# A change to a kernel

A Trainium2 kernel in raw Bass. Each change is traced through the code before it is run; then its result is given, and at the end why.

## The inputs

From the reference program:

~~~python
D_MODEL = 2048
BATCH = 1
SEQ = 256
DEPTH = 1
DEC_BATCH = 8
DEC_SEQ = 1
PAST_LEN = 1024
PAGE_SIZE = 128
N_HEADS = 8
HEAD_DIM = 64
V_DIM = 2 * HEAD_DIM
ATTN_QK = N_HEADS * 2 * HEAD_DIM
ATTN_WIDTH = N_HEADS * V_DIM
D_CONV = 1024
CONV_WIDTH = 3
D_FF = 5632
ROPE_THETA = 500000.0
ROT_DIM = HEAD_DIM // 4
Q_BLOCK = 128
LN_EPS = 1e-5
NEG_INF = -1e30
DEEPNORM_ALPHA = (2.0 * DEPTH) ** 0.25
DEEPNORM_BETA = (8.0 * DEPTH) ** -0.25
SPLIT_SIZES = (ATTN_QK, ATTN_QK, ATTN_WIDTH, D_CONV, D_CONV, D_CONV, D_MODEL, D_MODEL)
SPLIT_OFFSETS = [int(o) for o in np.cumsum(SPLIT_SIZES)[:-1]]
D_IN = int(sum(SPLIT_SIZES))
kernel_name = 'hybrid_diffattn_shortconv_macaron_deepnorm_step'
_drawn_inputs = setup_inputs
def setup_inputs(seed: int = 0) -> dict:
    key = jax.random.key(seed)
    ks = jax.random.split(key, 24)
    n_pages = PAST_LEN // PAGE_SIZE
    n_used = DEC_BATCH * n_pages
    n_pool = n_used + (n_used + 3) // 4
    def nrm(k, shape, scale):
        return jax.random.normal(k, shape, jnp.float32) * scale
    return {
        'x_prompt': nrm(ks[0], (BATCH, SEQ, D_MODEL), 1.0),
        'x_sample': nrm(ks[1], (DEC_BATCH, DEC_SEQ, D_MODEL), 1.0),
        'cache_k': nrm(ks[2], (DEPTH, n_pool, PAGE_SIZE, N_HEADS, V_DIM), 1.0),
        'cache_v': nrm(ks[3], (DEPTH, n_pool, PAGE_SIZE, N_HEADS, V_DIM), 1.0),
        'state_conv': nrm(ks[4], (DEPTH, DEC_BATCH, CONV_WIDTH - 1, D_CONV), 1.0),
        'page_table': jax.random.permutation(ks[5], n_pool)[:n_used].reshape(DEC_BATCH, n_pages).astype(jnp.int32),
        'ln_g': 1.0 + nrm(ks[6], (DEPTH, 3, D_MODEL), 0.02),
        'ln_b': nrm(ks[7], (DEPTH, 3, D_MODEL), 0.02),
        'ffn1_w_gate': nrm(ks[8], (DEPTH, D_MODEL, D_FF), D_MODEL ** -0.5),
        'ffn1_w_up': nrm(ks[9], (DEPTH, D_MODEL, D_FF), D_MODEL ** -0.5),
        'ffn1_w_down': nrm(ks[10], (DEPTH, D_FF, D_MODEL), D_FF ** -0.5 * DEEPNORM_BETA),
        'w_in': nrm(ks[11], (DEPTH, D_MODEL, D_IN), D_MODEL ** -0.5),
        'conv_w': nrm(ks[12], (DEPTH, CONV_WIDTH, D_CONV), CONV_WIDTH ** -0.5),
        'lambda_q1': nrm(ks[13], (DEPTH, HEAD_DIM), 0.1),
        'lambda_k1': nrm(ks[14], (DEPTH, HEAD_DIM), 0.1),
        'lambda_q2': nrm(ks[15], (DEPTH, HEAD_DIM), 0.1),
        'lambda_k2': nrm(ks[16], (DEPTH, HEAD_DIM), 0.1),
        'subln_g': 1.0 + nrm(ks[17], (DEPTH, V_DIM), 0.02),
        'w_attn_out': nrm(ks[18], (DEPTH, ATTN_WIDTH, D_MODEL), ATTN_WIDTH ** -0.5 * DEEPNORM_BETA),
        'w_conv_out': nrm(ks[19], (DEPTH, D_CONV, D_MODEL), D_CONV ** -0.5 * DEEPNORM_BETA),
        'w_o': nrm(ks[20], (DEPTH, D_MODEL, D_MODEL), D_MODEL ** -0.5 * DEEPNORM_BETA),
        'ffn2_w_gate': nrm(ks[21], (DEPTH, D_MODEL, D_FF), D_MODEL ** -0.5),
        'ffn2_w_up': nrm(ks[22], (DEPTH, D_MODEL, D_FF), D_MODEL ** -0.5),
        'ffn2_w_down': nrm(ks[23], (DEPTH, D_FF, D_MODEL), D_FF ** -0.5 * DEEPNORM_BETA),
    }
def setup_inputs(seed=0):
    import zlib
    import numpy as np
    out = dict(_drawn_inputs(seed))
    spreads = {}
    factors = {'lambda_q1': 7.841, 'lambda_k1': 8.0, 'lambda_q2': 7.725, 'lambda_k2': 8.0, 'subln_g': 8.0}
    for name, (base, spread) in spreads.items():
        noise = np.random.default_rng([zlib.crc32(name.encode()), seed]).standard_normal(out[name].shape)
        drawn = base * np.exp(spread * noise) if base else spread * noise
        out[name] = __import__('jax').numpy.asarray(drawn.astype(out[name].dtype))
    for name, factor in factors.items():
        out[name] = (out[name] * factor).astype(out[name].dtype)
    return out
~~~

## The kernel

This version passes the check below. Parts that the changes do not touch are left out, as marked.

~~~python
import itertools
from contextlib import ExitStack, contextmanager
import numpy as np
import concourse.bass as bass
from concourse import mybir
ALU = mybir.AluOpType
ACT = mybir.ActivationFunctionType
F32 = mybir.dt.float32
F32R = mybir.dt.float32r
I32 = mybir.dt.int32
AX = mybir.AxisListType.X
P = 128
D = 2048
T = 256
B = 8
N = T + B
F = 5632
HEADS, HD, VD = 8, 64, 128
DC = 1024
PAGE, PAGES = 128, 8
DT, FT, AT = D // P, F // P, DC // P
KC, MC = 2, 4
RING = 4
LEAD = 3
WARM = 9
WC = MC * P
ALPHA = 2.0 ** 0.25
# ... lines 28 to 40 stand in the diff
NEG = -1e30
ROT = 8
SLOTS = PAGES + 1
PT = 2
PAGE_SLOTS = 9
SEQS = 4
GROUPS = B // SEQS
HEAD_STATS = 22
LATE = DT - MC
# ... lines 50 to 56 left out
    def add(self, by=1):
# ... lines 58 to 84 left out
def program(nc, a, out):
    with ExitStack() as ctx:
# ... lines 87 to 98 left out
        TILE = N * 4
# ... lines 100 to 117 left out
        y_norm = shifted("y_norm", [P, DT, N], F32, x_at + DT * TILE)
# ... lines 119 to 122 left out
        ident = at("ident", [P, P])
        ones = at("ones", [P, P])
# ... lines 125 to 135 left out
        shift = at("shift", [P, N])
        mean_at = top
        mean = at("mean", [P, N])
        mean_sq = at("mean_sq", [P, N])
        rstd = at("rstd", [P, N])
# ... lines 141 to 151 left out
        EVEN, ODD, EARLY = RAW + 6, LATE // 2 * (RAW + 6) + 40, 3328
        NEXT, LOW, PAIR = RAW + 62, 640, 1296
# ... lines 154 to 158 left out
        def raw_tile(t, lo, cols):
            if t < LATE:
                first = 2 * PAIR + EARLY * lo + ODD * (t % 2) + EVEN * (t // 2)
            else:
                pair, k = divmod(t - LATE, KC)
                first = PAIR * pair + LOW * lo + NEXT * k
            return raw[:, first:first + cols]
        def early_columns(lo):
            first = 2 * PAIR + EARLY * lo
# ... lines 168 to 239 left out
        ps = ctx.enter_context(nc.psum_tensor("ps", [P, 8, 512], F32))
# ... lines 241 to 265 left out
        dve_step = sem("dve_step")
# ... lines 267 to 275 left out
        ln_mean = sem("ln_mean")
        ln_mean_sq = sem("ln_mean_sq")
        ln_inverse = sem("ln_inverse")
        ln_spread = sem("ln_spread")
        ln_centred = sem("ln_centred")
        pe_centred = sem("pe_centred")
        ln_spread_copied = sem("ln_spread_copied")
# ... lines 283 to 286 left out
        y_from_act = sem("y_from_act")
        y_from_dve = sem("y_from_dve")
        y_from_pool = sem("y_from_pool")
        ln_mean_copied = sem("ln_mean_copied")
# ... lines 291 to 358 left out
        y_stored = sem("y_stored")
# ... lines 360 to 384 left out
        SOFTMAX = [K_MULT[PAGES_K // 2 - 1] + 2, K_MULT[-1] + 2]
# ... lines 386 to 410 left out
        def _(sp):
            n = Count()
            def chunk(w, k0, col):
                sp.wait_ge(w_lo_ready, n.add())
                s = (n.n - 1) % RING
                src = w[k0 * P:(k0 + KC) * P, bass.ds(col, WC)].rearrange("(k p) n -> p k n", p=P)
                sp.dma_start(w_raw[:, s], src).then_inc(w_landed[s], 16)
            def x_pair(i):
                two = slice(KC * i, KC * (i + 1))
                sp.dma_start(y_norm[:, two], a["x_t"][:, two]).then_inc(x_in[i], 16)
# ... lines 421 to 454 left out
            def out_proj(w, chunks):
                with loop(sp, OUT_PAIRS, (n, 2 * chunks)) as i:
                    out_pair(w, chunks, i)
            def page_numbers(order, first, count):
                return nc.values_load_multi_w_load_instructions(
                    page_ids[0:1, order, first:first + count], engines=[mybir.EngineType.SP],
                    min_val=0, max_val=a["cache_k"].shape[1] - 1)[1]
            def page(cache, number, i):
                slot = i % PAGE_SLOTS
                sp.dma_start(kv_ring[:, slot], cache[0, bass.ds(number, 1)].rearrange("a k h e -> (a k) (h e)")
                             ).then_inc(kv_landed[slot], 16)
            numbers = {}
            def pages(x):
                for i, (_, kind, n_) in enumerate(PAGE_ORDER):
                    if PAGE_LOAD[i] != x:
                        continue
                    if i == 0:
                        sp.wait_ge(page_ids_in, 32)
                        sp.wait_ge(ln_mean, 1)
# ... lines 474 to 476 left out
                    if i >= PAGE_SLOTS:
                        _, was, m = PAGE_ORDER[i - PAGE_SLOTS]
                        if was == "k":
                            sp.wait_ge(k_free, m + 1)
                        else:
                            sp.wait_ge(v_free, m // SEQS + 1)
# ... lines 483 to 487 left out
                    pages((p - 2) * K_CH + c)
            x = 0
            for _, _, w, col, chunks in PANELS:
                for c in range(chunks):
                    chunk(a[w][0], KC * c, col)
                    pages(x)
                    x += 1
# ... lines 495 to 511 stand in the diff
        def _(pool):
            nc.gpsimd.memset(ones[:], 1.0).then_inc(made, 1)
            nc.gpsimd.memset(ident[:], 0.0).then_inc(made, 1)
            nc.gpsimd.memset(eps[:, 0:1], LN_EPS / ALPHA ** 2).then_inc(made, 1)
            nc.gpsimd.memset(eps[:, 1:2], LN_EPS).then_inc(made, 1)
            nc.gpsimd.memset(pick[:], 0.0).then_inc(made, 1)
            pool.wait_ge(made, 5)
            nc.gpsimd.affine_select(out=ident[:], in_=ident[:], compare_op=ALU.not_equal, fill=1.0, base=0,
                                    pattern=[[-1, P]], channel_multiplier=1).then_inc(made, 1)
            for g in range(GROUPS):
                for part in range(2):
                    if part == 1:
                        pool.wait_ge(made, 7 + 2 * g)
                    nc.gpsimd.affine_select(out=pick[:, g], in_=pick[:, g], compare_op=ALU.not_equal, fill=1.0,
                                            base=-(2 * g + part) * HEADS, pattern=[[-1, HEADS], [-P // SEQS, SEQS]],
# ... lines 527 to 536 left out
            def query(b):
                pool.dma_start(q_bcast[:, b % SEQS], q_scratch[b:b + 1].broadcast_to([P, DC])
                               ).then_inc(qb_landed[b % SEQS], 16)
            def gather_rotated(z):
                for half, c in itertools.product(range(2), range(2)):
                    first = c * HD + half * ROT
                    pool.dma_start(rot[c * HD:(c + 1) * HD, half], z[first:first + ROT, :, 0:T]).then_inc(rot_in, 16)
            def put_back(k, z):
                pool.wait_ge(roped, k)
                for half, c in itertools.product(range(2), range(2)):
                    first = c * HD + half * ROT
                    pool.dma_start(z[first:first + ROT, :, 0:T], rot[c * HD:(c + 1) * HD, half]).then_inc(rot_back, 16)
# ... lines 549 to 567 left out
            pool.wait_ge(ln_mean_copied, 1)
            for i in POOL_CENTRES:
                two = y[:, KC * i:KC * (i + 1)]
                nc.gpsimd.tensor_tensor(two, two, mean[:].rearrange("p (a n) -> p a n", a=1).broadcast_to([P, KC, N]),
                                        ALU.add).then_inc(ln_centred, 1)
            for t in POOL_SHIFTS:
                pool.wait_ge(ln_scaled, (NORMS - 1) * DT + KC * (t // KC + 1))
                nc.gpsimd.tensor_scalar(y_norm[:, t], y_norm[:, t], ln_g[:, NORMS - 1, t:t + 1], ln_b[:, NORMS - 1, t:t + 1],
                                        ALU.mult, ALU.add).then_inc(y_from_pool, 1)
        @block.tensor
        def _(pe):
# ... lines 579 to 592 left out
            def panel_chunk(banks, hi, lo, c, chunks, ready=None, first_bank=None, last_bank=None, by_tile=True):
                pe.wait_ge(w_lo_ready, n.add() + RING)
                s = (n.n - 1) % RING
                if c == 0 and ready is not None:
                    for k in range(KC):
                        pe.wait_ge(*ready(k))
                        for m in range(MC):
                            if k == 0:
                                bank_free(banks, m, first_bank, last_bank)
                            mm = products(banks, s, m, k, hi, lo, k, False)
                    mm.then_inc(w_used, 1)
# ... lines 604 to 606 left out
                if c < chunks - 1 or not by_tile:
                    for k, m in itertools.product(range(KC), range(MC)):
# ... lines 609 to 611 left out
                        mm = products(banks, s, m, k, hi, lo, c * KC + k, last)
                        if last and m < MC - 1:
                            mm.then_inc(tile_done, 1)
                    mm.then_inc(w_used, 1)
                    return
                for m in range(MC):
                    for k in range(KC):
                        kt = c * KC + k
                        mm = products(banks, s, m, k, hi, lo, kt, kt == chunks * KC - 1)
                    mm.then_inc(w_used if m == MC - 1 else tile_done, 1)
# ... lines 622 to 628 left out
            def side_by_side(hi, lo, chunks, ready):
# ... lines 630 to 642 left out
                for k in range(KC):
                    for s in range(1 - k, 2):
# ... lines 645 to 649 left out
                        for m in range(MC):
                            if k == 0:
                                bank_free(s, m, None, None)
                            mm = products(s, s, m, k, hi, lo, k, False)
                        if k == KC - 1:
                            mm.then_inc(w_used, 1)
                n.add()
                pe.wait_ge(*ready(2 * KC - 1))
                for k in range(KC):
# ... lines 659 to 662 left out
                    for m in range(MC):
                        mm = products(0, 2, m, k, hi, lo, KC + k, False)
                mm.then_inc(w_used, 1)
# ... lines 666 to 669 left out
            def panel_by_tile(banks, hi, lo, chunks):
# ... lines 671 to 676 left out
                for m in range(MC):
                    for c, s in zip((chunks - 2, chunks - 1), slots):
                        for k in range(KC):
                            kt = c * KC + k
                            mm = products(banks, s, m, k, hi, lo, kt, kt == chunks * KC - 1)
                        if m == MC - 1:
                            mm.then_inc(w_used, 1)
                        elif c == chunks - 1:
                            mm.then_inc(tile_done, 1)
# ... lines 686 to 694 left out
            def first_panels(k):
                for banks, c in itertools.product(range(2), range(K_CH)):
# ... lines 697 to 701 left out
                    for m in range(MC):
# ... lines 703 to 705 left out
                        for kk in range(KC):
# ... lines 707 to 711 left out
                            mm = nc.tensor.matmul(acc, wl, hi, start=False, stop=(kt == DT - 1))
                        if m == MC - 1:
                            mm.then_inc(w_used, 1)
                        elif c == K_CH - 1:
                            mm.then_inc(tile_done, 1)
# ... lines 717 to 734 left out
            def all_features(bank, x, start, stop):
                return nc.tensor.matmul(ps[:, bank, 0:N], ones[:], x, start=start, stop=stop)
            def by_block(bank, x, start, stop):
                for j in range(BLOCKS):
                    mm = nc.tensor.matmul(ps[QUARTER * j:QUARTER * (j + 1), bank, 0:BLOCK], ones[:, 0:QUARTER],
                                          x[:, BLOCK * j:BLOCK * (j + 1)], start=start, stop=stop, skip_group_check=True)
                return mm
            def out_and_norm(k, hi, lo, chunks, ready=None):
# ... lines 743 to 756 left out
                by_block(2, y_norm[:, DT - 2], True, False)
                all_features(0, one_sum[:], True, False)
                pe.wait_ge(out_of[1], uses[1](MC))
                by_block(1, y[:, DT - 1], False, True).then_inc(ln_sums, 1)
                pe.wait_ge(ln_partial, 2 * k)
                by_block(2, sq_sum[:], False, False)
                pe.wait_ge(ln_squared, 7 * k)
                by_block(2, y_norm[:, DT - 1], False, True).then_inc(ln_sums, 1)
                all_features(0, y[:, DT - 1], False, True).then_inc(ln_mean, 1)
# ... lines 766 to 776 stand in the diff
                        row = slice(QUARTER * j, QUARTER * j + 1)
# ... lines 778 to 792 stand in the diff
                                             z[:, t, j * P:(j + 1) * P], ident[:])
                mm.then_inc(turned, 1)
            def to_rows():
                nc.tensor.transpose(ps[0:ROWS, 4, 0:P], s_cols[:], ident[:]).then_inc(turned, 1)
            one = nc.const_aps.tensor(1.0, [P, P], F32)
            for _ in range(WARM):
                nc.tensor.matmul(ps[:, 2 * MC - 1, 0:P], one, one, start=True, stop=True)
            pe.sem_inc(w_used, RING)
# ... lines 801 to 804 left out
            def prompt_scores(h):
# ... lines 806 to 810 left out
                if h > NORMED[0][-1]:
                    pe.wait_ge(o_turned, sum(h > heads[-1] for heads in NORMED))
                    pe.wait_ge(o_new_ready, sum(x + new < HEAD[h] for x, new in zip(SOFTMAX, NEW_TOKEN)))
                for c in range(2):
                    q, k = z_q[c * HD:(c + 1) * HD, h], z_k[c * HD:(c + 1) * HD, h]
                    nc.tensor.matmul(ps[:, 4 + c, 0:P], q[:, 0:P], k[:, 0:P], start=True, stop=True)
                    mm = nc.tensor.matmul(ps[:, 4 + c, P:3 * P], q[:, P:T], k[:, 0:T], start=True, stop=True)
                mm.then_inc(sc_done, 1)
            def turn_attention(h):
                pe.wait_ge(at_ready, h + 1)
                for b in range(3):
                    mm = nc.tensor.transpose(ps[:, 4, b * P:(b + 1) * P], attn[:, b], ident[:])
                mm.then_inc(at_turned, 1)
# ... lines 824 to 829 left out
            def turn_out(i):
                pe.wait_ge(o_normed, i + 1)
                for k in range(len(NORMED[i]) * PT):
                    mm = nc.tensor.transpose(ps[:, 4 + k // 4, (k % 4) * P:(k % 4 + 1) * P],
                                             o_tok[:, k // PT, k % PT], ident[:])
                mm.then_inc(o_kept, 1)
            def page_values(step):
# ... lines 837 to 842 left out
                for half in (1, 0) if step == 0 else (0, 1):
                    if step == 0 and half == 0:
                        pe.wait_ge(o_new_ready, 1)
                    for k in range(SEQS):
                        at_page = PAD * (1 - g) + (k * SLOTS + j) * 2 * HEADS
                        rows = slice(k * P // SEQS, (k + 1) * P // SEQS)
                        mm = nc.tensor.matmul(ps[rows, 6 + half], s_flat[:, at_page:at_page + P // SEQS],
                                              kv_ring[:, slots[k], half * WC:(half + 1) * WC],
                                              start=(j == 0), stop=(j == PAGES - 1), skip_group_check=True)
                mm.then_inc(v_free, 1)
            def middle(x):
# ... lines 854 to 858 left out
                if x == LAMBDA_SUM:
                    pe.wait_ge(lam_prod_ready, 2)
                    nc.tensor.matmul(ps[:, 7, 0:2], ones[0:HD, :], lam_prod[:], start=True, stop=True).then_inc(lam_sum, 1)
# ... lines 862 to 879 left out
                for g in range(GROUPS):
                    turn, sums = SOFTMAX_BANKS[g]
                    if x == SOFTMAX[g] - 1:
# ... lines 883 to 885 left out
                        nc.tensor.transpose(ps[0:64, turn, 0:P], s_max[:], ident[:]).then_inc(ss_turned, 1)
                    if x == SOFTMAX[g] + 1:
                        pe.wait_ge(ss_diag, g + 1)
                        nc.tensor.matmul(ps[:, turn, 0:64], ones[0:64], s_diag[:], start=True, stop=True).then_inc(ss_bcast, 1)
                    if x == SOFTMAX[g] + 7:
                        pe.wait_ge(ss_sums, g + 1)
                        nc.tensor.matmul(ps[:, sums, 0:64], ones[:], s_max[:], start=True, stop=True).then_inc(ss_den, 1)
# ... lines 893 to 905 left out
                if x == BY_HEAD:
                    pe.wait_ge(sums_ready, 1)
                    for h in range(HEADS):
                        at_col = (h % MC) * (P - 1)
                        mm = nc.tensor.transpose(ps[:, 6 + h // MC, at_col:at_col + P], s_sums[:, h * VD:(h + 1) * VD], ident[:])
                    mm.then_inc(by_head, 1)
                if x == BY_HEAD + 3:
                    pe.wait_ge(os_square, 1)
                    nc.tensor.matmul(ps[:, 7, 0:B * HEADS], ones[:], o_sqs[:], start=True, stop=True).then_inc(os_sumsq, 1)
# ... lines 915 to 927 left out
        def _(sc):
# ... lines 929 to 948 left out
            def first_chunks():
                sc.wait_ge(x_in_first, 16)
                nc.scalar.activation(x_hi[:, 0], y_norm[:, 0], ACT.Copy).then_inc(x_hi_first, 1)
                for s in range(2):
                    sc.wait_ge(w_landed_first[s], 16)
                    nc.scalar.activation(w_hi[:, s, 0], w_raw[:, s, 0], ACT.Copy).then_inc(first_hi, 1)
                for s in range(2):
                    sc.wait_ge(w_landed[s], at_.landed[s].add(16))
                    n.add()
                    nc.scalar.activation(w_hi[:, s, 1], w_raw[:, s, 1], ACT.Copy).then_inc(w_hi_ready, 1)
                    if s == 0:
                        sc.wait_ge(x_in[0], 16)
                        nc.scalar.activation(x_hi[:, 1], y_norm[:, 1], ACT.Copy).then_inc(x_hi_ready, 1)
            def third_chunk():
                sc.wait_ge(w_landed_third, 16)
                nc.scalar.activation(w_hi[:, 2, 0], w_raw[:, 2, 0], ACT.Copy).then_inc(third_hi, 1)
                sc.wait_ge(w_landed[2], at_.landed[2].add(16))
                n.add()
                nc.scalar.activation(w_hi[:, 2, 1], w_raw[:, 2, 1], ACT.Copy).then_inc(w_hi_ready, 1)
            def hi_pair(k, i):
                if k == 0:
                    two = slice(KC * i, KC * (i + 1))
                    sc.wait_ge(x_in[i], 16)
                    nc.scalar.activation(x_hi[:, two], y_norm[:, two], ACT.Copy).then_inc(x_hi_ready, 1)
                    return
                for t in range(KC * i, KC * (i + 1)):
                    sc.wait_ge(ln_scaled, (k - 1) * DT + t + 1)
# ... lines 976 to 1000 left out
            def h_high(i, done):
                sc.wait_ge(*done)
                nc.scalar.activation(h_hi[:, bass.ds(i * MC, MC)], hid[:], ACT.Copy).then_inc(h_hi_ready, 1)
# ... lines 1004 to 1025 left out
            def square(tiles):
                nc.scalar.activation(y_norm[:, tiles], y[:, tiles], ACT.Square).then_inc(ln_squared, 1)
            def out_and_norm(k, chunks):
# ... lines 1029 to 1032 left out
                if k < NORMS:
                    nc.scalar.activation(early_columns(0), early_gb(k), ACT.Copy).then_inc(raw_hi_ready, 1)
# ... lines 1035 to 1042 left out
                square(slice(2 * MC, 3 * MC))
# ... lines 1044 to 1049 left out
                for m in range(MC):
                    sc.wait_ge(out_of[1], out_n[1](m + 1 - MC))
                    square(slice(DT - MC + m, DT - MC + m + 1))
                if k < NORMS:
                    split_hi(1)
                    nc.scalar.activation(late_columns(0), late_gb(k), ACT.Copy).then_inc(raw_hi_ready, 1)
                    raw_tiles(k, range(LATE, DT))
                    split_hi(1)
                    sc.wait_ge(ln_mean, k)
                    nc.scalar.activation(mean_sq[:], mean[:], ACT.Square).then_inc(ln_mean_sq, 1)
                    split_hi(1)
                    sc.wait_ge(ln_var, k)
                    nc.scalar.activation(rstd[:], sq_sum[:], ACT.Sqrt, bias=eps[:, 0:1]).then_inc(ln_std, 1)
# ... lines 1063 to 1071 left out
                                first_panel_out(0, ACT.Silu, first_gu[:, 0])
                            split_hi(1)
                    split_hi(1)
                    return
                sc.wait_ge(ln_sums, 2 * k - 1)
                by_row = slice(0, BLOCKS * QUARTER)
                nc.scalar.activation(mean_sq[by_row, 0:BLOCK], ps[by_row, 1, 0:BLOCK], ACT.Square, scale=1.0 / D).then_inc(ln_mean_sq, 1)
                sc.wait_ge(ln_var, k)
                nc.scalar.activation(rstd[by_row, 0:BLOCK], sq_sum[by_row, 0:BLOCK], ACT.Sqrt, bias=eps[by_row, 0:1]).then_inc(ln_std, 1)
                sc.wait_ge(ln_mean, k)
                nc.scalar.activation(mean[:], ps[:, 0, 0:N], ACT.Copy, scale=-1.0 / D).then_inc(ln_mean_copied, 1)
                sc.wait_ge(ln_spread, 2)
                nc.scalar.activation(shift[:].rearrange("p (j n) -> p j n", n=BLOCK), ps[:, 1 + MC:2 * MC, 0:BLOCK], ACT.Copy
                                     ).then_inc(ln_spread_copied, 1)
                for t in ACT_SHIFTS:
# ... lines 1087 to 1096 stand in the diff
                nc.scalar.activation(dst, ps[:, bank:bank + 2].rearrange("p b n -> p (b n)"), ACT.Copy).then_inc(tok_ready, 1)
            def sample_rows(dst):
                k = tokens.n = tokens.n + 1
                sc.wait_ge(turned, k)
                nc.scalar.activation(dst, ps[0:ROWS, 4, 0:P], ACT.Copy).then_inc(tok_ready, 1)
            tokens.n = 0
            for k in range(KC):
                sc.dma_start(y_norm[:, k], a["x_t"][:, k]).then_inc(x_in_first if k == 0 else x_in[0], 16)
# ... lines 1105 to 1111 left out
            def prompt_exp(h):
                sc.wait_ge(sc_max, h + 1)
                for part in range(2):
                    for c in range(2):
                        blocks = prob[:, c, 0:1] if part == 0 else prob[:, c, 1:3]
                        i = 2 * part + c
                        nc.scalar.activation(blocks, blocks, ACT.Exp, bias=stats[:, h, 4 + i:5 + i],
                                             accum_out=stats[:, h, 8 + i:9 + i]).then_inc(sc_exp, 1)
            def attention_turned(h):
                sc.wait_ge(at_turned, h + 1)
                nc.scalar.activation(attn_t[:], ps[:, 4, 0:3 * P].rearrange("p (b q) -> p b q", b=3),
                                     ACT.Copy).then_inc(att_ready, 1)
            def prompt_out(h):
# ... lines 1125 to 1128 left out
                for part in range(2):
                    o = ps[:, 5, part * VD:(part + 1) * VD]
                    first = stats[:, h, 12 + 2 * part:13 + 2 * part]
                    nc.scalar.activation(o_tok[:, h - NORMED[i][0], part], o, ACT.Copy, scale=first)
                    nc.scalar.activation(o, o, ACT.Square, scale=first,
                                         accum_out=stats[:, h, 18 + part:19 + part]).then_inc(o_ready, 1)
# ... lines 1135 to 1153 left out
            def sample_columns(z):
                nc.scalar.activation(s_cols[:].rearrange("p (b t) -> p t b", t=AT), z[:, :, T:N], ACT.Copy).then_inc(cols_ready, 1)
# ... lines 1156 to 1158 left out
            for x in range(LEAD, MIDDLE + LEAD):
# ... lines 1160 to 1180 left out
                if x == K_TURN + LEAD + 6:
                    sc.wait_ge(s_roped, 2)
                    sc.dma_start(out["k_sample"].rearrange("b (t d) -> (b t) d", d=P), qk_s[:]).then_inc(k_sample_stored, 16)
                if x == LATE_STORES:
                    sc.wait_ge(rot_back, 2 * ROT_BACK)
                    sc.dma_start(out["k_prompt_t"].rearrange("(t p) n -> p t n", p=P), z_k[:, :, 0:T]).then_inc(k_prompt_stored, 16)
                if x == LATE_STORES + 3:
                    sc.wait_ge(tok_ready, 4)
                    sc.dma_start(out["v_prompt"].rearrange("(j p) e -> p j e", p=P), v_tok[:]).then_inc(kv_stored, 16)
                if x == V_TURN + LEAD + 1:
                    tokens(v_tok[:, 0], 4)
                    tokens(v_tok[:, 1], 6)
                    nc.scalar.activation(v_new[:], z_v[:, :, T:N], ACT.Copy).then_inc(v_new_ready, 1)
                if x == V_TURN + LEAD + 2:
                    sc.wait_ge(v_new_ready, 1)
                    sc.dma_start(out["v_sample_t"], v_new[:]).then_inc(kv_stored, 16)
# ... lines 1197 to 1202 left out
                for i, heads in enumerate(NORMED):
# ... lines 1204 to 1207 left out
                    if x == NORM[i] + LEAD + 2:
                        sc.wait_ge(o_kept, i + 1)
                        nc.scalar.activation(
                            o_all[:, heads[0]:heads[-1] + 1, 0:T],
                            ps[:, 4:6].rearrange("p b n -> p (b n)")[:, 0:len(heads) * T].rearrange("p (h n) -> p h n", n=T),
                            ACT.Copy, scale=subln[:]).then_inc(o_turned, 1)
# ... lines 1214 to 1218 left out
                if x == SOFTMAX[1] + 12:
                    sc.wait_ge(ss_attn, 2)
                    sc.wait_ge(v_free, PAGES)
                    nc.scalar.activation(s_rows, s_attn(1), ACT.Copy).then_inc(ss_kept, 1)
# ... lines 1223 to 1269 left out
        def _(v):
# ... lines 1271 to 1275 left out
            def then(ins):
                ins.then_inc(dve_step, 1)
                v.wait_ge(dve_step, own.add())
# ... lines 1279 to 1293 left out
            def residual(t0, shifted=False):
                part = y[:, bass.ds(t0, MC)]
# ... lines 1296 to 1307 left out
            def over_tiles(x, tiles):
                return x.rearrange("p (a n) -> p a n", a=1).broadcast_to([P, tiles, N])
# ... lines 1310 to 1315 left out
            def centre(i):
                two = y[:, KC * i:KC * (i + 1)]
# ... lines 1318 to 1342 left out
            def lo_pair(k, i):
                if k == 0:
                    two = slice(KC * i, KC * (i + 1))
# ... lines 1346 to 1374 left out
            def norm_and_apply(k, chunks, factor):
# ... lines 1376 to 1380 left out
                sum_four(sq_sum, y_norm, 3 * MC).then_inc(ln_partial, 1)
                split_lo(2)
                v.wait_ge(ln_sums, 2 * k)
                V.tensor_scalar(mean[:], ps[:, MC, 0:N], 1.0 / D, None, ALU.mult).then_inc(ln_mean, 1)
# ... lines 1385 to 1391 left out
                v.wait_ge(ln_mean, k)
# ... lines 1393 to 1410 left out
            def first_panel_out(banks, dst):
# ... lines 1412 to 1417 left out
                V.tensor_tensor(dst, acc[:, :, 0:N], over_tiles(rstd[:], MC), ALU.mult).then_inc(out_of[banks], MC)
# ... lines 1419 to 1423 left out
            def out_and_norm(k, chunks, factor):
# ... lines 1425 to 1430 left out
                sum_four(one_sum, y, 0, first=True).then_inc(ln_first, 1)
# ... lines 1432 to 1434 left out
                V.tensor_tensor(y[:, 0:MC], y[:, 0:MC], over_tiles(shift[:], MC), ALU.subtract).then_inc(ln_shifted, 1)
# ... lines 1436 to 1447 left out
                for p in range(1, 3):
# ... lines 1449 to 1452 left out
                    then(sum_four(one_sum, y, MC * p))
# ... lines 1454 to 1457 left out
                    then(sum_four(sq_sum, y_norm, MC * p))
# ... lines 1459 to 1466 left out
                def add_squares(m, signal=None):
                    v.wait_ge(ln_squared, 7 * k - 3 + m)
                    ins = V.tensor_tensor(sq_sum[:], sq_sum[:], y_norm[:, DT - MC + m], ALU.add)
                    if signal is None:
                        then(ins)
                    else:
                        ins.then_inc(signal, 1)
                def add_sums(m):
# ... lines 1475 to 1478 left out
                    ins = V.tensor_tensor(one_sum[:], one_sum[:], y[:, DT - MC + m], ALU.add)
                    if m < MC - 2:
                        then(ins)
                    else:
                        ins.then_inc(ln_partial, 1)
                    if m == 1:
                        add_squares(0)
                residual_panel(1, chunks, 3 * MC, factor, after=add_sums)
                v.wait_ge(ln_sums, 2 * k)
                v.wait_ge(ln_mean_sq, k)
                by_row = slice(0, BLOCKS * QUARTER)
                V.scalar_tensor_tensor(sq_sum[by_row, 0:BLOCK], ps[by_row, 2, 0:BLOCK], 1.0 / D, mean_sq[by_row, 0:BLOCK],
                                       ALU.mult, ALU.subtract).then_inc(ln_var, 1)
# ... lines 1492 to 1500 stand in the diff
                        v.wait_ge(ln_centred, POOL_CENTRES.index(i) + 1)
                    elif i in PE_CENTRES:
                        j = PE_CENTRES.index(i)
                        v.wait_ge(pe_centred, j + 1)
                        first, second = CENTRE_BANKS[j % 2]
                        v.wait_ge(ln_spread_copied, 1)
                        centred = ps[:, first:second + 1:second - first, 0:N]
                        inverse = shift[:].rearrange("p (j n) -> p j n", n=BLOCK)
                    V.tensor_tensor(y_norm[:, two].rearrange("p a (j n) -> p a j n", n=BLOCK),
                                    centred.rearrange("p a (j n) -> p a j n", n=BLOCK),
                                    inverse.rearrange("p (a j) n -> p a j n", a=1).broadcast_to([P, KC, BLOCKS, BLOCK]),
                                    ALU.mult).then_inc(ln_scaled, KC)
                v.wait_ge(ln_scaled, k * DT)
                for t in DVE_SHIFTS:
                    V.tensor_scalar(y_norm[:, t], y_norm[:, t], ln_g[:, k - 1, t:t + 1], ln_b[:, k - 1, t:t + 1],
                                    ALU.mult, ALU.add).then_inc(y_from_dve, 1)
# ... lines 1517 to 1589 left out
            def rope_prompt():
                for f in range(2):
                    ins = V.tensor_tensor(rot_t[:, f], rot[:], rot_cs[:, f].rearrange("p (a n) -> p a n", a=1)
# ... lines 1593 to 1617 left out
            def prompt_attn(h):
# ... lines 1619 to 1625 left out
                for i, b in ((0, slice(0, 1)), (1, slice(1, 3))):
                    ins = V.scalar_tensor_tensor(attn[:, b].rearrange("p b k -> p (b k)"),
# ... lines 1628 to 1631 left out
            def head_norm(i):
                heads = slice(NORMED[i][0], NORMED[i][-1] + 1)
                v.wait_ge(o_std, i + 1)
                rstd = stats[:, heads, 20:22]
# ... lines 1636 to 1656 left out
            def softmax(x, g):
                first = SOFTMAX[g]
# ... lines 1659 to 1695 left out
            def conv(x):
                taps = [conv_state[:, :, :, 0], conv_state[:, :, :, 1], u[:, :, T:N]]
                for half in range(2):
# ... lines 1699 to 1708 left out
                    for back in (1, 2):
                        if x == CONV + 5 + 4 * back + 2 * half:
                            for t in range(MC * half, MC * (half + 1)):
                                ins = V.scalar_tensor_tensor(conv_o[:, t, back:T], u[:, t, 0:T - back], conv_w[:, 2 - back, t:t + 1],
# ... lines 1713 to 1721 left out
                if x == CONV + 2:
                    V.tensor_copy(conv_new[:, :, :, 0], conv_state[:, :, :, 1]).then_inc(conv_new_ready, 1)
                    V.tensor_copy(conv_new[:, :, :, 1], u[:, :, T:N]).then_inc(conv_new_ready, 1)
                    for j in range(3):
                        ins = V.tensor_tensor(conv_t[:, j], taps[j],
# ... lines 1727 to 1742 left out
            for x in range(LEAD, MIDDLE + LEAD):
# ... lines 1744 to 1797 left out
                if x == BY_HEAD + LEAD + 1:
                    v.wait_ge(by_head, 1)
                    v.wait_ge(o_new_ready, 2)
                    for four in range(2):
                        heads = slice(MC * four, MC * (four + 1))
                        sums = ps[:, 6 + four].rearrange("p (h k g x s) -> p x s h g k", h=MC, k=SEQS, g=GROUPS, x=2)[:, 0, MC * four]
                        o = o_all[:, heads, T:N].rearrange("p h (g k) -> p h g k", k=SEQS)
                        ins = V.tensor_tensor(o, sums, o_new[:, heads].rearrange("p h (g k) -> p h g k", k=SEQS), ALU.add)
                    ins.then_inc(seqs_out, 1)
                if x == BY_HEAD + 8:
                    v.wait_ge(os_std, 1)
                    then(V.reciprocal(o_sqs[:], o_sqs[:]))
                    V.scalar_tensor_tensor(o_all[:, :, T:N], o_all[:, :, T:N], subln[:],
                                           o_sqs[:].rearrange("p (h b) -> p h b", b=B), ALU.mult, ALU.mult).then_inc(o_scaled, 1)
# ... lines 1812 to 1830 left out
                    V.tensor_tensor(m_lo[:, four], sig_conv[:, four], m_hi[:, four].bitcast(F32), ALU.subtract).then_inc(m_ready, 1)
            out_and_norm(2, K_CH, 1.0 / ALPHA)
            ffn(2, norm=3)
def rope_tables():
    inv = np.power(np.float32(500000.0), -np.arange(0, 2 * ROT, 2, dtype=np.float32) / np.float32(2 * ROT))
    ang = (np.arange(PAGE * PAGES + 1, dtype=np.float32)[:, None] * inv.astype(np.float32)).astype(np.float32)
    both = np.stack([np.cos(ang), np.sin(ang)]).astype(np.float32)
    prompt = np.broadcast_to(both[:, :T].transpose(2, 0, 1)[None, :, None], (2, ROT, HEADS, 2, T)).reshape(P, 2, T)
# ... lines 1839 to 1845 stand in the diff
    from concourse.bass_utils import run_bass_kernel_spmd
    x = {k: np.asarray(v) for k, v in inputs.items()}
    feats = lambda v, t: v.reshape(-1, t, P).transpose(2, 0, 1)
    arrays = {k: x[k] for k in _PLAIN}
    arrays |= {
        "x_t": np.concatenate([x["x_prompt"][0], x["x_sample"][:, 0]]).T.reshape(DT, P, N).transpose(1, 0, 2),
        "page_table": x["page_table"].reshape(1, -1),
        "page_table_by_step": x["page_table"].reshape(B // SEQS, SEQS, PAGES).transpose(0, 2, 1).reshape(1, -1),
        "ln_g": feats(x["ln_g"], DT), "ln_b": feats(x["ln_b"], DT), "conv_w": feats(x["conv_w"], AT),
        "state_conv": x["state_conv"][0].reshape(B, 2, AT, P).transpose(3, 2, 0, 1),
        "rope_prompt": rope_tables()[0], "rope_sample": rope_tables()[1],
        "subln_g": x["subln_g"].reshape(P, 1),
        "lambdas": np.concatenate([x["lambda_" + k] for k in ("q1", "k1", "q2", "k2")]).T,
    }
    nc = bacc.Bacc("TRN2", target_bir_lowering=False, num_devices=1)
    feed, args, outs = {}, {}, {}
    for name, v in arrays.items():
        v = np.ascontiguousarray(v)
        feed["in_" + name] = v
        args[name] = nc.dram_tensor("in_" + name, v.shape, mybir.dt.from_np(v.dtype), kind="ExternalInput").ap()
    for name, shape in _OUTS.items():
        outs[name] = nc.dram_tensor("out_" + name, shape, F32, kind="ExternalOutput").ap()
# ... lines 1868 to 1874 stand in the diff
            r["conv_prompt_t"].transpose(2, 1, 0).reshape(1, 1, 2, DC),
            r["k_sample"].reshape(1, B, 1, *heads), r["v_sample_t"].transpose(2, 1, 0).reshape(1, B, 1, *heads),
            r["conv_sample_t"].transpose(2, 3, 1, 0).reshape(1, B, 2, DC))
~~~

## The check

Each version is built for the chip and then run in the instruction-level simulator with its race detector on. The run must end, and the outputs must be finite and agree with the reference within bounds. A version can fail by a data race, a semaphore race, a deadlock, NaN or inf, wrong values, a read of memory that it has not written, or a refusal by the build. The simulator fills memory that was never written with NaN and refuses most reads of bytes that still belong to an earlier tile.

## Change 1, to the kernel above

~~~diff
--- before.py
+++ after.py
@@ -28,13 +28,14 @@
 LN_EPS = 1e-5
 NORMS = 3
 PAIRS = DT // KC
-POOL_CENTRES = (1, 3, 5, 7)
-PE_CENTRES = (2, 4, 6)
-CENTRE_BANKS = (0, 4), (6, 7)
+POOL_CENTRES = (1, 3, 4)
+PE_CENTRES = (2, 5, 7)
+DVE_CENTRES = (0, 6)
+CENTRE_BANKS = (4, 5), (6, 7)
 BLOCKS, BLOCK, QUARTER = 3, 88, 32
-ACT_SHIFTS = (0, 1, 2, 3, 4, 5, 6, 7, 10, 11, 12)
-POOL_SHIFTS = (8, 9, 13)
-DVE_SHIFTS = (14, 15)
+ACT_SHIFTS = (0, 1, 2, 3, 4, 5, 6, 8, 10, 12)
+POOL_SHIFTS = (7, 9, 11, 13, 14)
+DVE_SHIFTS = (15,)
 ROWS = B * AT
 LAMBDA_INIT = 0.8 - 0.6
 SCALE = HD ** -0.5
@@ -495,17 +496,15 @@
             out_proj(a["w_attn_out"][0], A_CH)
             out_proj(a["w_o"][0], K_CH)
             ffn(a["ffn2_w_gate"][0], a["ffn2_w_up"][0], a["ffn2_w_down"][0])
-            y_out = out["y_t"].rearrange("(t p) n -> p t n", p=P)
-            for i in range(PAIRS - 2):
-                two = slice(KC * i, KC * (i + 1))
-                if KC * i in POOL_SHIFTS:
-                    sp.wait_ge(y_from_pool, POOL_SHIFTS.index(KC * i) + KC)
-                else:
-                    sp.wait_ge(y_from_act, ACT_SHIFTS.index(KC * i) + KC)
-                sp.dma_start(y_out[:, two], y_norm[:, two]).then_inc(y_stored, 16)
-            sp.wait_ge(y_from_dve, len(DVE_SHIFTS))
-            sp.dma_start(y_out[:, DT - KC:DT], y_norm[:, DT - KC:DT]).then_inc(y_stored, 16)
-            sp.wait_ge(y_stored, 16 * PAIRS)
+            y_out = out["y_t"]
+            stores = [slice(0, 1), slice(1, KC)] + [slice(KC * i, KC * (i + 1)) for i in range(1, PAIRS - 1)]
+            for part in stores:
+                sp.wait_ge(y_from_act, sum(t < part.stop for t in ACT_SHIFTS))
+                from_pool = sum(t < part.stop for t in POOL_SHIFTS)
+                if from_pool > 0:
+                    sp.wait_ge(y_from_pool, from_pool)
+                sp.dma_start(y_out[:, part], y_norm[:, part]).then_inc(y_stored, 16)
+            sp.wait_ge(y_stored, 16 * (len(stores) + 1))
             sp.wait_ge(kv_stored, 16 * 2)
             sp.wait_ge(conv_stored, 16 * 2)
         @block.gpsimd
@@ -766,11 +765,9 @@
                 def keep(i, a):
                     nc.tensor.matmul(ps[:, CENTRE_BANKS[i % 2][a], 0:N], ident[:], y[:, KC * PE_CENTRES[i] + a],
                                      start=True, stop=False)
-                def less_mean(i):
-                    for a in range(KC):
-                        mm = nc.tensor.matmul(ps[:, CENTRE_BANKS[i % 2][a], 0:N], ident[:], mean[:], start=False, stop=True)
-                    mm.then_inc(pe_centred, 1)
-                keep(0, 1)
+                def less_mean(i, a):
+                    return nc.tensor.matmul(ps[:, CENTRE_BANKS[i % 2][a], 0:N], ident[:], mean[:], start=False, stop=True)
+                keep(0, 0)
                 pe.wait_ge(ln_inverse, 1)
                 for first in (1, 1 + MC):
                     for j in range(BLOCKS):
@@ -778,15 +775,17 @@
                         mm = nc.tensor.matmul(ps[:, first + j, 0:BLOCK], ones[row], rstd[row, 0:BLOCK], start=True, stop=True)
                     mm.then_inc(ln_spread, 1)
                 pe.wait_ge(ln_mean_copied, 1)
-                keep(0, 0)
-                less_mean(0)
+                less_mean(0, 0)
                 pe.wait_ge(ln_spread_copied, 1)
+                keep(0, 1)
+                less_mean(0, 1).then_inc(pe_centred, 1)
                 for i in range(1, len(PE_CENTRES)):
                     if i >= 2:
                         pe.wait_ge(ln_scaled, (NORMS - 1) * DT + KC * (PE_CENTRES[i - 2] + 1))
                     for a in range(KC):
                         keep(i, a)
-                    less_mean(i)
+                    less_mean(i, 0)
+                    less_mean(i, 1).then_inc(pe_centred, 1)
             def to_tokens(z, j, bank):
                 for t in range(AT):
                     mm = nc.tensor.transpose(ps[:, bank + t // 4, (t % 4) * P:(t % 4 + 1) * P],
@@ -1087,10 +1086,10 @@
                     sc.wait_ge(ln_scaled, (k - 1) * DT + KC * (t // KC + 1))
                     nc.scalar.activation(y_norm[:, t], y_norm[:, t], ACT.Identity, bias=ln_b[:, k - 1, t:t + 1],
                                          scale=ln_g[:, k - 1, t:t + 1]).then_inc(y_from_act, 1)
-                two = slice(DT - 2 * KC, DT - KC)
-                sc.wait_ge(y_from_act, len(ACT_SHIFTS))
+                two = slice(DT - KC, DT)
                 sc.wait_ge(y_from_pool, len(POOL_SHIFTS))
-                sc.dma_start(out["y_t"].rearrange("(t p) n -> p t n", p=P)[:, two], y_norm[:, two]).then_inc(y_stored, 16)
+                sc.wait_ge(y_from_dve, len(DVE_SHIFTS))
+                sc.dma_start(out["y_t"][:, two], y_norm[:, two]).then_inc(y_stored, 16)
             def tokens(dst, bank):
                 k = tokens.n = tokens.n + 1
                 sc.wait_ge(turned, k)
@@ -1492,9 +1491,14 @@
                 v.wait_ge(ln_std, k)
                 V.reciprocal(rstd[by_row, 0:BLOCK], rstd[by_row, 0:BLOCK]).then_inc(ln_inverse, 1)
                 v.wait_ge(ln_mean_copied, 1)
-                then(V.tensor_tensor(y[:, 0:KC], y[:, 0:KC], over_tiles(mean[:], KC), ALU.add))
+                def less_mean(i):
+                    two = y[:, KC * i:KC * (i + 1)]
+                    then(V.scalar_tensor_tensor(two, over_tiles(ps[:, 0, 0:N], KC), -1.0 / D, two, ALU.mult, ALU.add))
+                less_mean(DVE_CENTRES[0])
                 v.wait_ge(ln_spread, 1)
                 for i in range(PAIRS):
+                    if i == PE_CENTRES[0]:
+                        less_mean(DVE_CENTRES[1])
                     two = slice(KC * i, KC * (i + 1))
                     centred, inverse = y[:, two], ps[:, 1:1 + BLOCKS, 0:BLOCK]
                     if i in POOL_CENTRES:
@@ -1839,7 +1843,7 @@
     return prompt, np.broadcast_to(both[:, -1], (ROWS, 2, ROT))
 _PLAIN = ["cache_k", "cache_v", "ffn1_w_gate", "ffn1_w_up", "ffn1_w_down", "w_in", "w_attn_out", "w_conv_out",
           "w_o", "ffn2_w_gate", "ffn2_w_up", "ffn2_w_down"]
-_OUTS = {"y_t": (D, N), "k_prompt_t": (DC, T), "v_prompt": (T, DC), "k_sample": (B, DC), "v_sample_t": (P, AT, B),
+_OUTS = {"y_t": (P, DT, N), "k_prompt_t": (DC, T), "v_prompt": (T, DC), "k_sample": (B, DC), "v_sample_t": (P, AT, B),
          "conv_prompt_t": (P, AT, 2), "conv_sample_t": (P, AT, B, 2)}
 def kernel(**inputs):
     import concourse.bacc as bacc
@@ -1868,7 +1872,7 @@
     program(nc, args, outs)
     r = run_bass_kernel_spmd(nc, [feed], core_ids=[0]).results[0]
     r = {k: r["out_" + k] for k in _OUTS}
-    yt = r["y_t"].T
+    yt = r["y_t"].transpose(2, 1, 0).reshape(N, D)
     heads = (HEADS, VD)
     return (yt[:T].reshape(1, T, D), yt[T:].reshape(B, 1, D),
             r["k_prompt_t"].T.reshape(1, 1, T, *heads), r["v_prompt"].reshape(1, 1, T, *heads),
~~~

### Trace

1. The hunks in order.
   - Constants: `POOL_CENTRES` (1,3,4), `PE_CENTRES` (2,5,7), new `DVE_CENTRES` (0,6), `CENTRE_BANKS` (4,5),(6,7), and the three shift lists.
   - SP: final stores of `y_norm`, one per part. Semaphores `y_from_act`, `y_from_pool`, `y_stored`.
   - PE: `less_mean(i, a)` is split per tile. `keep(0, 0)` comes early, `keep(0, 1)` after `ln_spread_copied`. Banks 4 to 7, semaphore `pe_centred`.
   - ACT: the last store becomes tiles 14 and 15, waiting on Pool and DVE.
   - DVE: centring of pairs 0 and 6 reads PSUM bank 0 instead of `mean`.
   - `_OUTS["y_t"]` becomes (P, DT, N), and the host transposes it back.

2. Coverage of centring. There are eight pairs, PAIRS = 16/2. Pool has 1,3,4, PE has 2,5,7 and DVE has 0,6, each exactly once. For i = 1,3,4 DVE waits `ln_centred` at 1,2,3, matching Pool's loop order. For i = 2,5,7 it waits `pe_centred` at 1,2,3.
   Shifts: ACT has 0–6,8,10,12 (ten), Pool 7,9,11,13,14 (five), DVE 15 (one). That is all sixteen tiles, with none twice.

3. PE banks. The spread loop runs `for first in (1, 1 + MC)` with j = 0..2, so it writes banks 1,2,3 and then 5,6,7. `keep(0, 0)` goes to `CENTRE_BANKS[0][0]` = 4, outside both sets. The old early keep went to `[0][1]` of (0, 4), also bank 4. Its tile is now 4 instead of 5; both are finished values, since PE has already waited `out_of[1]` and the sums. The group in bank 4 stays open across the spread matmuls. By the Trainium skill's PSUM page, a `first_mm` clears only the bank it targets, so bank 4 keeps its bits, and `less_mean(0, 0)` with start=False adds to the kept tile.

4. Could `keep(0, 1)`, now in bank 5, destroy the spread value that ACT still has to read? ACT copies `ps[:, 1 + MC:2 * MC, 0:BLOCK]`, banks 5–7, into `shift` and increments `ln_spread_copied`. PE executes `pe.wait_ge(ln_spread_copied, 1)` before `keep(0, 1)`. The overwrite is therefore after the read, and likewise for banks 6 and 7 at i = 1.

5. `pe_centred` for the first pair is attached only to `less_mean(0, 1)`. Is bank 4 complete by then? `less_mean(0, 0)` was issued earlier on PE, and the skill's TensorE page says matmuls complete in program order, so the single increment covers both banks. For i = 1 and 2 all four matmuls precede the increment.

6. Reuse of banks 4,5 at i = 2 (pair 7). The wait is `ln_scaled` >= 32 + 2*(2+1) = 38. DVE adds KC = 2 per pair, so 38 is reached when pairs 0,1,2 are done, and pair 2 was the reader of banks 4,5. DVE's strided slice is `4:6:1` for that pair and `6:8:1` for pair 5, the right banks in ascending tile order. The old form `0:5:4` gave the same kind of mapping. Pair 7 is read from 4,5 after `pe_centred` 3.

7. New DVE instruction: `V.scalar_tensor_tensor(two, over_tiles(ps[:, 0, 0:N], KC), -1.0 / D, two, ALU.mult, ALU.add)`. It computes sum * (-1/D) + y. ACT's `mean` is the same sum with scale -1/D, so the sign agrees with the old add. Only one tensor input is PSUM; the other and the output are SBUF. This meets the PSUM page's limit of one PSUM tensor input for VectorE. The argument order matches the `ln_var` instruction. Shapes are [P,2,N] on all three, with `over_tiles` splitting a [P,N] view. The output names the same elements as the second input, at the same step.

8. Who writes bank 0, and does anything overwrite it? `all_features(0, y[:, DT - 1], False, True).then_inc(ln_mean, 1)` ends the sum. ACT waits `ln_mean` and reads bank 0, then increments `ln_mean_copied`, for which DVE waits. Thus the sum is complete and ACT's read of the bank is over before DVE starts, so no two engines meet there. Previously bank 0 was used for centring; with the new `CENTRE_BANKS` no printed instruction writes it afterwards. That matters for `less_mean(DVE_CENTRES[1])`, which reads bank 0 late, at i == 2: the spread uses 1–3 and 5–7, centring 4–7. The value is still the sum.

9. Pair 6 is now modified in place (y tiles 12,13). Could another engine still be reading it? ACT's squares of tiles 12,13 are covered by PE's `pe.wait_ge(ln_squared, 7 * k)` before `ln_mean`. PE's sum matmuls precede `ln_mean` in order. The old PE centring of pair 6 is gone; PE now keeps tiles 4,5,10,11,14,15. Pool touches tiles 2,3,6–9. No set overlaps DVE's 0,1,12,13. Pair 7, formerly changed by Pool, is unmodified when PE reads it, so its mean is subtracted once. The same holds for pair 5.
   DVE's later read of y pair 6 at i = 6 follows `then`, which waits `dve_step`, so the same-engine read-after-write is guarded.

10. Name capture: the nested `less_mean` has its own `two`, and the loop sets its own `two` after the call at i == 2. Pair 2's slice is not disturbed.

11. Deadlock test. DVE reaches pair 2 after Pool's first centre, needing `pe_centred` 1 and `ln_spread_copied`. ACT gives the latter after `ln_spread` 2, which PE gives after `ln_inverse`. None needs `ln_scaled`. Pair 5 needs PE's i = 1, which has no scaled wait. Pair 7 needs `ln_scaled` 38, reached at pair 2. Pool finishes its centres before its first shift wait: t = 7 needs 32+8 = 40, and t = 14 needs 48. No cycle.

12. SP stores. `stores` is 0:1, 1:2, 2:4, 4:6, 6:8, 8:10, 10:12, 12:14, eight parts. ACT waits: 1,2,4,6,7,8,9,10. Pool waits: none for the first four, then 1 (tile 7), 2 (9), 3 (11), 4 (13). Each producer increments in list order, so part 6:8 with act 7 means tile 6 done and pool 1 means tile 7 done. At 12:14, act 10 covers tile 12 and pool 4 covers 13. ACT stores 14:16 after pool 5 (tile 14) and DVE 1 (tile 15).
   `y_stored`: eight plus one, each 16, is 144 = 16 * (8 + 1). Only the full total is waited for, so DMA completions in any order cannot satisfy it early.

13. Shift reads. DVE waits `ln_scaled` 48 before tile 15. ACT's t = 12 waits 32 + 14 = 46, pair 6 scaled. Adjacent tiles of a pair go to different engines in pairs 3 to 7, but each writes only its own tile in place.

14. Output layout: DRAM [p, t, n] receives `y_norm[p, t, n]`. The host's `transpose(2, 1, 0)` gives [n, t, p], reshaped to feature t*128+p, the order `x_t` used. DMA shapes match, including [P,1,N].

15. No fault was found. The riskiest new access is DVE's late read of bank 0, closed by `CENTRE_BANKS = (4, 5), (6, 7)` with `v.wait_ge(ln_mean_copied, 1)`. Next is the bank 5 overwrite, closed by `pe.wait_ge(ln_spread_copied, 1)`. The forecast is a pass.

Verdict before the run: it passes the check (chance of passing: 93 in 100).

### Result

The version passed the check.

## Why change 1 passed

A near version failed with a data race:

~~~text
PsumBankConflict: PSUM bank conflict (core 0): DVE READ(ps) and the earlier Activation READ(ps) both use PSUM bank 0, partitions 0-31, and nothing orders them: the earlier instruction is Activation instruction #1165 and engine DVE is only synchronized with Activation instructions through #1164.
Prior Instruction I-18696 : ACT Activation wait:S[ln_mean]>=3 out=[dt.float32@mean_71_set:[[264, 128], [1, 264]]] in=[dt.float32@ps_set:[[4096, 128], [1, 264]], 0, -0.00048828125, 0] func=ActivationFunctionType.Copy  update:S[ln_mean_copied]++1
[cut]
~~~

From that version to this one (the hunks that bear on the fault; 5 others are left out):

~~~diff
--- before.py
+++ after.py
@@ -1489,5 +1491,5 @@
                 v.wait_ge(ln_std, k)
                 V.reciprocal(rstd[by_row, 0:BLOCK], rstd[by_row, 0:BLOCK]).then_inc(ln_inverse, 1)
-                v.wait_ge(ln_mean, k)
+                v.wait_ge(ln_mean_copied, 1)
                 def less_mean(i):
                     two = y[:, KC * i:KC * (i + 1)]
~~~

The easiest place to break is the new DVE centring. `V.scalar_tensor_tensor(two, over_tiles(ps[:, 0, 0:N], KC), ...)` reads PSUM bank 0, which ACT also reads in `nc.scalar.activation(mean[:], ps[:, 0, 0:N], ACT.Copy, scale=-1.0 / D)`. `v.wait_ge(ln_mean_copied, 1)` keeps them apart, because ACT's copy itself carries that increment.

The near version had `v.wait_ge(ln_mean, k)` there. ACT's copy waits for the same event: the message prints `wait:S[ln_mean]>=3` and `update:S[ln_mean_copied]++1`. PE's increment thus releases both readers. DVE is synchronized only through Activation #1164, while the copy is #1165. The message does not print the DVE instruction; it is likely the first `less_mean`, since it follows that wait.

The deciding rule is that two engines may not be unordered on one PSUM bank, even when both only read. The message shows the simulator enforcing it, and the Trainium skill's PSUM page states it per bank and 32-partition quadrant, with read against read measured as a collision on trn2. The kernel before the change centred pair 0 from `mean` in SBUF after `ln_mean_copied`, so that add did not touch bank 0; DVE read bank 0 only later, for the pairs that PE centred there, after `pe_centred`. For the near version a chip collision is likely if the reads overlap; not run.

The trace in hindsight. The forecast was right. Step 8 decided it: it names bank 0, ACT's read of it, and `ln_mean_copied` as the order between the two reads, which is exactly what the near run lacked. Recounted: `ln_scaled` 38 for reuse of banks 4 and 5, 46 for tile 12, eight SP stores plus one, and 144 for `y_stored` all stand. The result settles, for the simulator, the operand form of `scalar_tensor_tensor` (step 7), the group left open in bank 4 (step 3) and the output layout (step 14). Step 9 rests partly on left-out lines, where other readers of `y` could stand.

To carry over. When an operand moves from an SBUF copy to the PSUM bank it was copied from, check that the new reader waits for the copying engine's completion, not merely for the matmul; on trn2 two engines' reads of one bank and quadrant collide.
